# Two-layer hybrid trunk: delta-rule and windowed attention, linear recurrence, MLPs

A Trainium2 kernel in raw Bass, and a series of changes to it. Each change is traced through the code, then its result is given.

The kernel streams weight pairs from HBM through four `raw` slots; the scalar engine copies each into a high part `wH`, and the vector engine subtracts to get the low part `wL`. The tensor engine multiplies both parts with split activations into one of two PSUM sets, and `copy_low` and `add_parts` join the partial products. Pool adds squares for the norms, applies the level masks and issues most side loads, while the even layer mixes delta-rule heads with attention and the odd layer runs gates and `tensor_tensor_scan`. Buffers of separate phases share SBUF through `ExitStack` scopes. All order between engines comes from counted semaphores, and `link` makes an engine wait for its own instruction before it uses the output.

## The inputs

The reference program's inputs, by name, type and shape:

~~~text
x: float32 [1, 256, 2048]
norm_g: float32 [2, 4, 2048]
w_in_even: float32 [1, 2048, 5648]
w_out_even: float32 [1, 2048, 2048]
attn_sinks: float32 [1, 16]
rel_bias: float32 [32, 16]
gdn_conv_w: float32 [1, 4, 3072]
gdn_a_log: float32 [1, 8]
gdn_dt_bias: float32 [1, 8]
gdn_norm_g: float32 [1, 128]
w_in_odd: float32 [1, 2048, 4096]
w_out_odd: float32 [1, 2048, 2048]
rec_conv_w: float32 [1, 4, 2048]
rec_conv_b: float32 [1, 2048]
lru_gate_w: float32 [1, 2, 8, 256, 256]
lru_gate_b: float32 [1, 2, 2048]
lru_lambda: float32 [1, 2048]
w_up: float32 [2, 2048, 8192]
w_down: float32 [2, 8192, 2048]
~~~

## The kernel

This version passes the check below. Parts that the changes do not touch are left out, as marked.

~~~python
from contextlib import ExitStack
import concourse.bass as bass
from concourse import mybir
import numpy as np
ALU = mybir.AluOpType
ACT = mybir.ActivationFunctionType
AXX = mybir.AxisListType.X
F32 = mybir.dt.float32
F32R = mybir.dt.float32r
P = 128
T = 256
D = 2048
KT = D // P
EPS = 1e-6
NEG = -1e30
HEADS_A, KV_HEADS, DH = 16, 4, 64
HEADS_B = 8
C = 128
NCH = T // C
HG = 4
FF = 4 * D
LRU_C = 8.0
PAIR = 2
BW = 512
SLOTS = 4
BT = BW // P
EVEN_QKV, EVEN_GATE, EVEN_ATT = 6, 2, 3
PP_IN = D // (P * PAIR)
MLP_PARTS = 2
HT = FF // P // MLP_PARTS
UP_BLOCKS = HT // BT
PP_DOWN = HT // PAIR
MLP_PAIRS = MLP_PARTS * (UP_BLOCKS * PP_IN + (D // BW) * PP_DOWN)
PAIRS_EVEN_IN = (EVEN_QKV + EVEN_GATE + EVEN_ATT) * PP_IN
PAIRS_OUT = (D // BW) * PP_IN
PAIRS_ODD = 4 * PP_IN + 4 * (2 + PP_IN)
TOTAL_PAIRS = PAIRS_EVEN_IN + PAIRS_OUT + MLP_PAIRS + PAIRS_ODD + PAIRS_OUT + MLP_PAIRS
COL_G = 0
COL_CONVB = COL_G + 8 * KT
COL_GN = COL_CONVB + 4 * 24
COL_RCW = COL_GN + 1
COL_RCB = COL_RCW + 4 * KT
COL_GB = COL_RCB + KT
COL_LAM = COL_GB + 2 * KT
NCOLS = COL_LAM + KT
REL = 384
LEVELS = 7
K_ID, K_ONES, K_TRI = 0, P, 2 * P
K_LEV = 3 * P
NCONST = K_LEV + LEVELS * P
# ... lines 51 to 68 left out
def trunk(nc, x_d, stream_d, ba_d, cols_d, rows_d, rel_bias_d, const_d, onehot_d, out_d):
    bias_rows_d = nc.dram_tensor("bias_rows", (P, HEADS_A, REL), F32).ap()
    with ExitStack() as ctx:
        def sb(name, shape, dt=F32, where=ctx):
            return where.enter_context(nc.sbuf_tensor(name, shape, dt))
        sems = {}
        def S(name):
            if name not in sems:
                sems[name] = ctx.enter_context(nc.semaphore(name))
            return sems[name]
        ps = ctx.enter_context(nc.psum_tensor("ps", [P, 8, 512], F32))
# ... lines 80 to 86 left out
        con = sb("con", [P, NCONST])
        r_pre = sb("r_pre", [P, T])
        r_post = sb("r_post", [P, T])
        ssq = sb("ssq", [P, BT, T])
        sq = sb("sq", [P, BT, T])
        ident, ones, tri = (con[:, k:k + P] for k in (K_ID, K_ONES, K_TRI))
        def g_col(layer, which, k):
            c0 = COL_G + (layer * 4 + which) * KT
            return cols[:, c0 + k:c0 + k + 1]
        eps_col = sb("eps_col", [P, 1])[:, 0:1]
        even = ExitStack()
        qkv = sb("qkv", [P, 24, T], where=even)
        gate = sb("gate", [P, HEADS_B, T], where=even)
        att = sb("att", [P, 12, T], where=even)
        ba_w = sb("ba_w", [P, KT, 16], where=even)
        ba_s = sb("ba_s", [P, KT, 2, 16], F32R, where=even)
        with ExitStack() as tmp:
            zp = sb("zp", [P, BT, T + 3], where=tmp)
            cv = sb("cv", [P, BT, T], where=tmp)
        with ExitStack() as tmp:
# ... lines 107 to 114 left out
            X = sb("X", [P, NCH, HG, C], where=tmp)
            XT = sb("XT", [P, NCH, HG, C], where=tmp)
# ... lines 117 to 120 left out
        MT = kb[:, :, :].rearrange("p h (c t) -> p c h t", c=NCH)
# ... lines 122 to 139 left out
            av = sb("av", [P, 2, 2, T], where=tmp)
            qv = sb("qv", [P, 2, 2, T], where=tmp)
            hv = sb("hv", [P, BT, T], where=tmp)
            ge = sb("ge", [P, BT, T], where=tmp)
            lc = sb("lc", [P, 8, KT], where=tmp)
        with ExitStack() as tmp:
            hid = sb("hid", [P, HT, 2, T], F32R, where=tmp)
            y = sb("y", [P, KT, T], where=tmp)
            ev = sb("ev", [P, BT, T], where=tmp)
        def MT4(c, h):
            return kb[:, :, :].rearrange("p h (c t) -> p (h c) t", c=NCH)[:, HG * c + h]
        UPS = {"up00": 0, "up01": 1, "up10": 2, "up11": 3}
        SECOND = {"down01": 0, "down11": 1}
        block = ctx.enter_context(nc.Block())
        starts, pair0, block0 = {}, 0, 0
        for name, blocks, pairs in (("even_in", 11, PAIRS_EVEN_IN), ("even_out", 4, PAIRS_OUT),
                                    ("up00", UP_BLOCKS, UP_BLOCKS * PP_IN), ("down00", 4, 4 * PP_DOWN),
                                    ("up01", UP_BLOCKS, UP_BLOCKS * PP_IN), ("down01", 4, 4 * PP_DOWN),
                                    ("odd_x", 4, 4 * PP_IN), ("odd_g", 12, 4 * (2 + PP_IN)),
                                    ("odd_out", 4, PAIRS_OUT),
                                    ("up10", UP_BLOCKS, UP_BLOCKS * PP_IN), ("down10", 4, 4 * PP_DOWN),
                                    ("up11", UP_BLOCKS, UP_BLOCKS * PP_IN), ("down11", 4, 4 * PP_DOWN)):
# ... lines 162 to 166 left out
            def __init__(self, eng, sem):
                self.eng, self.sem, self.n = eng, sem, 0
            def link(self, ins):
                ins.then_inc(self.sem, 1)
                self.n = self.n + 1
                self.eng.wait_ge(self.sem, self.n)
# ... lines 173 to 179 left out
        def rep(ap, n):
            return ap.unsqueeze(len(ap.shape)).to_broadcast(list(ap.shape) + [n])
        def tokens(ap):
            return ap.unsqueeze(1).to_broadcast([P, BT, T])
        def tiles(buf, i, n=BT):
            return buf[:, n * i:n * i + n] if isinstance(i, int) else buf[:, bass.ds(n * i, n)]
        def one(buf, i):
            return buf[:, i] if isinstance(i, int) else buf[:, bass.ds(i, 1)].rearrange("p o t -> p (o t)")
        def col(i):
            return cols[:, i:i + 1] if isinstance(i, int) else cols[:, bass.ds(i, 1)]
        def chunked(ap):
            return ap.rearrange("p h (c t) -> p c h t", c=NCH)
        STATS = {"even_pre": 0, "even_post": 1, "mlp0_pre": 2, "mlp0_post": 3,
                 "odd_pre": 4, "odd_post": 5, "mlp1_pre": 6, "mlp1_post": 7}
        PRES = {"even": 0, "mlp0": 1, "odd": 2, "mlp1": 3}
        LAYER = {"even": 0, "mlp0": 0, "odd": 1, "mlp1": 1}
        WHICH = {"even": 0, "mlp0": 2, "odd": 0, "mlp1": 2}
        lam = cols[:, COL_LAM:COL_LAM + KT]
        @block.sync
        def _(sp):
            sp.dma_start(cols[:, :], cols_d).then_inc(S("cols_in"), 16)
            for i in range(4):
                sp.dma_start(x[:, 4 * i:4 * i + 4], x_d[:, 4 * i:4 * i + 4]).then_inc(S(f"x_in{i}"), 16)
            for i in range(SLOTS):
                sp.dma_start(raw[:, i], stream_d[i]).then_inc(S(f"raw_in{i}"), 16)
            with sp.Fori(1, TOTAL_PAIRS // SLOTS) as q:
                for i in range(SLOTS):
                    sp.wait_ge(S("lo_ready"), SLOTS * (q - 1) + i + 1)
                    sp.dma_start(raw[:, i], stream_d[bass.ds(SLOTS * q + i, 1)].rearrange("o p n -> (o p) n")
                                 ).then_inc(S(f"raw_in{i}"), 16)
            for i in range(4):
                sp.wait_ge(S("x_ready"), 12 + i + 1)
                sp.dma_start(out_d[:, 4 * i:4 * i + 4], x[:, 4 * i:4 * i + 4]).then_inc(S("out_stored"), 16)
            sp.wait_ge(S("out_stored"), 64)
        @block.gpsimd
        def _(pool):
            pool.dma_start(con[:, :], const_d).then_inc(S("con_in"), 16)
            pool.dma_start(ba_w[:, :, :], ba_d).then_inc(S("ba_in"), 16)
            def add_squares(name):
                m = STATS[name]
                for i in range(1, 4):
                    pool.wait_ge(S("squared"), 4 * m + i + 1)
                    if i > 1:
                        pool.wait_ge(S("squares_added"), 3 * m + i - 1)
                    nc.gpsimd.tensor_tensor(ssq[:, :, :], ssq[:, :, :], sq[:, :, :], ALU.add
                                            ).then_inc(S("squares_added"), 1)
            add_squares("even_pre")
            pool.wait_ge(S("even_in_done"), 1)
            pool.dma_start(rows[:, :], rows_d).then_inc(S("rows_in"), 16)
            for g in range(2):
                for l in range(LEVELS):
                    if l == 0:
                        pool.wait_ge(S("at_ready"), g + 1)
                    else:
                        pool.wait_ge(S("p_ready"), 2 * (LEVELS * g + l))
                    if l == 1:
                        pool.wait_ge(S("xt0_ready"), g + 1)
                    mask = con[:, K_LEV + l * P:K_LEV + (l + 1) * P].unsqueeze(1).to_broadcast([P, 2 * HG, C])
                    nc.gpsimd.tensor_tensor(kb[:, :, :].rearrange("p h (c t) -> p (h c) t", c=NCH),
                                            At[:, :, :, :].rearrange("p c h t -> p (c h) t"), mask, ALU.mult
                                            ).then_inc(S("mt_ready"), 1)
            pool.wait_ge(S("gdn_done"), 1)
            pool.dma_start(rows_a[:, :], rows_d).then_inc(S("rows_a_in"), 16)
            pool.dma_start(rel_sb[:, :], rel_bias_d).then_inc(S("rel_in"), 16)
            pool.dma_start(oh_sb[:, :], onehot_d).then_inc(S("rel_in"), 16)
            for j in range(2):
                pool.dma_start(ksw[DH * j:DH * j + DH, :, :], att[DH * (1 - j):DH * (1 - j) + DH, 8:10, :]
                               ).then_inc(S("ksw_in"), 16)
            pool.wait_ge(S("brow_ready"), 1)
            pool.dma_start(bias_rows_d.rearrange("p h m -> h p m"),
                           brow[:, :].unsqueeze(1).to_broadcast([HEADS_A, P, REL])).then_inc(S("bias_stored"), 16)
            pool.wait_ge(S("bias_stored"), 16)
            skew = bass.AP(bias_rows_d.tensor, T - 1 - C, [[HEADS_A * REL - 1, P], [REL, HEADS_A], [1, T]])
            pool.dma_start(bias[:, :, :], skew).then_inc(S("bias_in"), 16)
            for name in list(STATS)[1:]:
                add_squares(name)
        @block.scalar
        def _(act):
            chain = Chain(act, S("act_chain"))
            ACTIVATE = nc.scalar.activation
            def split(q, i):
                s = i % SLOTS
                act.wait_ge(S(f"raw_in{s}"), 16 * (q + i // SLOTS) + 16)
                act.wait_ge(S("slots_free"), SLOTS * q + i + 1)
                ACTIVATE(wH[:, s], raw[:, s].rearrange("p (k n) -> p k n", k=PAIR), ACT.Copy
                         ).then_inc(S("hi_ready"), 1)
            def splits(q, i, a, b):
                for k in range(a, b):
                    split(q, i + SLOTS + k)
            def copy_low(q, done, B, s):
                act.wait_ge(S("slots_free"), SLOTS * q + done + SLOTS)
                ACTIVATE(lowp[:, s], ps[:, 4 * s:4 * s + 4, T:2 * T], ACT.Copy).then_inc(S("low_copied"), 1)
            def square(name, i, src):
                m = STATS[name]
                if i == 0 and m > 0:
                    act.wait_ge(S("sum_ready"), m)
                if i > 1:
                    act.wait_ge(S("squares_added"), 3 * m + i - 1)
                elif i == 1 and m > 0:
                    act.wait_ge(S("squares_added"), 3 * m)
                ACTIVATE(ssq[:, :, :] if i == 0 else sq[:, :, :], src, ACT.Square).then_inc(S("squared"), 1)
            def std(name, out, s):
                m = STATS[name]
                act.wait_ge(S("sum_ready"), m + 1)
                if name.endswith("_post") is False and m > 0:
                    pass
                ACTIVATE(out[:, :], ps[:, 4 * s + 3, 0:T], ACT.Sqrt, scale=1.0 / D, bias=eps_col
                         ).then_inc(S("std_ready"), 1)
# ... lines 288 to 303 left out
            def even_block(b, q, s, func_out_of_previous):
                splits(q, 0, 0, 3)
                func_out_of_previous()
                splits(q, 0, 3, PP_IN)
                copy_low(q, PP_IN, b, s)
            def silu(b, out):
                act.wait_ge(S("preact_ready"), b + 1)
                ACTIVATE(out, cv[:, :, :], ACT.Silu).then_inc(S("silu_done"), 1)
# ... lines 312 to 315 left out
            def two(i):
                for u in range(2):
                    b = 2 * i + 2 + u
                    even_block(b, 2 * b, u, lambda: silu(b - 1, qkv[:, bass.ds(4 * b - 4, 4)]))
# ... lines 320 to 333 left out
            for i in range(4):
                if i > 0:
                    act.wait_ge(S("qk_sums"), i)
                ACTIVATE(sq[:, :, :], qkv[:, 4 * i:4 * i + 4, :], ACT.Square).then_inc(S("qk_squared"), 1)
            act.wait_ge(S("qk_sums"), 4)
            ACTIVATE(qkr[:, :, :], ps[:, 2, 0:32].rearrange("p (c n) -> p c n", c=2), ACT.Sqrt, bias=eps_col
                     ).then_inc(S("qk_std"), 1)
            act.wait_ge(S("ba_ready"), 1)
            ACTIVATE(tok[:, 5, :], tok[:, 3, :], ACT.Exp, scale=-1.0).then_inc(S("beta_exp"), 1)
            ACTIVATE(tok[:, 6, :], tok[:, 7, :], ACT.Exp, scale=-1.0).then_inc(S("alpha_exp"), 1)
            act.wait_ge(S("rows_in"), 16)
            ACTIVATE(tok[:, 12, 0:8], rows[:, 8:16], ACT.Exp).then_inc(S("alog_exp"), 1)
            act.wait_ge(S("gam_ready"), 1)
            ACTIVATE(tok[:, 16, :], tok[:, 14, :], ACT.Exp).then_inc(S("egam"), 1)
            ACTIVATE(tok[:, 17, :], tok[:, 15, :], ACT.Exp).then_inc(S("edec"), 1)
            for g in range(2):
                act.wait_ge(S("rows_ready"), g + 1)
                if g > 0:
                    act.wait_ge(S("o_ready"), 2 * g)
                ACTIVATE(qd[:, :, :], ps[:, 4:8, 256:512], ACT.Exp).then_inc(S("egrow"), 1)
                act.wait_ge(S("diff_ready"), g + 1)
                ACTIVATE(dec[:, :, :, :], dec[:, :, :, :], ACT.Exp).then_inc(S("dec_exp"), 1)
# ... lines 356 to 372 left out
                ACTIVATE(At[:, :, :, :], ps[:, 4:6, :].rearrange("p c (h t) -> p c h t", h=HG), ACT.Sqrt,
                         scale=1.0 / C, bias=eps_col).then_inc(S("o_std"), 1)
                act.wait_ge(S("o_gated"), g + 1)
                for h in range(HG):
# ... lines 377 to 396 left out
            def to_y(name, b, q, pairs, s, last):
                splits(q, 0, 0, pairs if not last else pairs - SLOTS)
                copy_low(q, pairs, 0, s)
            def out_phase(phase, name, pairs, q0, s0, squares=True, ends=False):
                for b in range(4):
                    q = q0 + b * pairs // SLOTS
                    splits(q, 0, 0, pairs - SLOTS if ends and b == 3 else pairs)
                    copy_low(q, pairs, 0, (s0 + b) % 2)
                    if squares:
                        if phase in SECOND:
                            act.wait_ge(S("y_ready"), 4 * SECOND[phase] + b + 1)
                        else:
                            act.wait_ge(S("sets_free"), starts[phase][1] + b + 3)
                        square(name + "_post", b, y[:, 4 * b:4 * b + 4])
                if squares:
                    std(name + "_post", r_post, 0)
            def up_phase(phase, name):
                q0, B0 = starts[phase][0] // SLOTS, starts[phase][1]
                n0 = UPS[phase] * UP_BLOCKS
                def block_(b, s):
                    splits(q0 + 2 * b, 0, 0, PP_IN)
                    copy_low(q0 + 2 * b, PP_IN, 0, s)
                    if isinstance(b, int) and b == 0 and UPS[phase] % 2 == 0:
                        std(name + "_pre", r_pre, 1 - s)
                    act.wait_ge(S("relu_done"), n0 + b + 1)
                    ACTIVATE(tiles(hid, b)[:, :, 0, :], ev[:, :, :], ACT.Copy).then_inc(S("hidH"), 1)
                s0 = B0 % 2
                block_(0, s0)
                block_(1, 1 - s0)
                def two_(i):
                    for u in range(2):
                        block_(2 * i + 2 + u, (s0 + u) % 2)
                fori(act, chain, UP_BLOCKS // 2 - 1, 0, two_)
            def phase_args(phase):
                return starts[phase][0] // SLOTS, starts[phase][1] % 2
            out_phase("even_out", "even", PP_IN, *phase_args("even_out"))
            def mlp(l, name, ends):
                operand(name)
                up_phase(f"up{l}0", name)
                out_phase(f"down{l}0", name, PP_DOWN, *phase_args(f"down{l}0"), squares=False)
                up_phase(f"up{l}1", name)
                out_phase(f"down{l}1", name, PP_DOWN, *phase_args(f"down{l}1"), ends=ends)
# ... lines 439 to 443 left out
            for b in range(4):
# ... lines 445 to 449 left out
                act.wait_ge(S("xb_ready"), b + 1)
                ACTIVATE(xbs[:, 4 * b:4 * b + 4, 0, :], xb[:, 4 * b:4 * b + 4], ACT.Copy).then_inc(S("xbH"), 1)
            q0, B0 = starts["odd_g"][0] // SLOTS, starts["odd_g"][1]
            def gates(it, q, i0, sA, n):
                splits(q, i0, 0, 1)
                copy_low(q, i0 + 1, 0, sA)
                splits(q, i0 + 1, 0, 1)
                copy_low(q, i0 + 2, 0, 1 - sA)
                i1 = i0 + 2
                splits(q, i1, 0, 1)
                for u in range(2):
                    act.wait_ge(S("sets_free"), B0 + 3 * it + u + 3)
                    for j in range(4):
                        c_ = lc[:, j // 2, bass.ds(4 * it + 2 * u + j % 2, 1)]
                        ACTIVATE(gt[:, u, j], gt[:, u, j], ACT.Exp, scale=-1.0, bias=c_).then_inc(S("gate_exp"), 1)
                splits(q, i1, 1, 3)
                act.wait_ge(S("gate_sig"), it + 1)
                for u in range(2):
                    for j in range(2):
                        c_ = lc[:, 2, bass.ds(4 * it + 2 * u + j, 1)]
                        ACTIVATE(th[:, u, j], gt[:, u, j], ACT.Tanh, scale=c_)
                        ACTIVATE(av[:, u, j], gt[:, u, j], ACT.Exp, scale=c_).then_inc(S("a_ready"), 1)
                act.wait_ge(S("a_ready"), 4 * it + 4)
                ACTIVATE(qv[:, :, :, :], av[:, :, :, :], ACT.Square).then_inc(S("a_squared"), 1)
                splits(q, i1, 3, 5)
                act.wait_ge(S("q_ready"), it + 1)
                ACTIVATE(qv[:, :, :, :], qv[:, :, :, :], ACT.Sqrt, scale=-1.0).then_inc(S("q_sqrt"), 1)
                splits(q, i1, 5, 8)
                copy_low(q, i1 + PP_IN, 0, sA)
                act.wait_ge(S("ge_ready"), it + 1)
                ACTIVATE(ge[:, :, :], ge[:, :, :], ACT.Gelu_apprx_tanh).then_inc(S("gelu_done"), 1)
                act.wait_ge(S("hg_ready"), it + 1)
                ACTIVATE(tiles(xbs, it)[:, :, 0, :], hv[:, :, :], ACT.Copy).then_inc(S("hgH"), 1)
            def two_gates(i):
                gates(2 * i, q0 + 5 * i, 0, B0 % 2, 0)
                gates(2 * i + 1, q0 + 5 * i, 10, (B0 + 1) % 2, 0)
            fori(act, chain, 2, 0, two_gates)
            out_phase("odd_out", "odd", PP_IN, *phase_args("odd_out"))
            mlp(1, "mlp1", True)
        @block.vector
        def _(dve):
            chain = Chain(dve, S("dve_chain"))
            link = chain.link
            V = nc.vector
            nc.vector.memset(eps_col, EPS).then_inc(S("eps_ready"), 1)
            dve.sem_inc(S("slots_free"), SLOTS)
            dve.sem_inc(S("sets_free"), 2)
            nc.vector.memset(zp[:, :, 0:3], 0.0)
            def split(q, i):
                s = i % SLOTS
                dve.wait_ge(S("hi_ready"), SLOTS * q + i + 1)
                V.tensor_tensor(wL[:, s], raw[:, s].rearrange("p (k n) -> p k n", k=PAIR), wH[:, s].bitcast(F32),
                                ALU.subtract).then_inc(S("lo_ready"), 1)
            def splits(q, i, a, b):
                for k in range(a, b):
                    split(q, i + SLOTS + k)
            def add_parts(out, B, s):
                dve.wait_ge(S("low_copied"), B + 1)
                V.tensor_tensor(out, ps[:, 4 * s:4 * s + 4, 0:T], lowp[:, s], ALU.add).then_inc(S("sets_free"), 1)
                dve.wait_ge(S("sets_free"), B + 3)
            def rstd(name, buf):
                dve.wait_ge(S("std_ready"), STATS[name] + 1)
                link(V.reciprocal(buf[:, :], buf[:, :]))
# ... lines 513 to 518 left out
            def post(name):
# ... lines 520 to 529 left out
                dve.wait_ge(S("x_ready"), 4 * n + 4)
            def convolve(buf, out, tap_col, k0, bias_col=None):
                for tap in range(4):
                    for j in range(BT):
# ... lines 534 to 544 left out
                return last
            def log1p(w_, z, p, e, out):
                link(V.tensor_scalar_add(w_, e, 2.0))
                link(V.reciprocal(w_, w_))
# ... lines 549 to 558 left out
            def even_block(b, q, s):
                splits(q, 0, 0, PP_IN)
                if not isinstance(b, int) or b < EVEN_QKV:
                    add_parts(zp[:, :, 3:3 + T], b, s)
                    if isinstance(b, int) and b == 0:
                        rstd("even_pre", r_pre)
                    link(V.tensor_tensor(zp[:, :, 3:3 + T], zp[:, :, 3:3 + T], tokens(r_pre[:, :]), ALU.mult))
                    if not isinstance(b, int) or b > 0:
                        dve.wait_ge(S("silu_done"), b)
                    convolve(zp, cv, lambda tap: COL_CONVB + tap * 24, 4 * b).then_inc(S("preact_ready"), 1)
                elif b < EVEN_QKV + EVEN_GATE:
                    dve.wait_ge(S("silu_done"), b)
                    add_parts(cv[:, :, :], b, s)
                    V.tensor_tensor(cv[:, :, :], cv[:, :, :], tokens(r_pre[:, :]), ALU.mult
                                    ).then_inc(S("preact_ready"), 1)
                else:
                    part = att[:, 4 * (b - 8):4 * (b - 8) + 4]
                    add_parts(part, b, s)
                    link(V.tensor_tensor(part, part, tokens(r_pre[:, :]), ALU.mult))
            even_block(0, 0, 0)
            even_block(1, 2, 1)
            def two(i):
                for u in range(2):
                    b = 2 * i + 2 + u
                    even_block(b, 2 * b, u)
            fori(dve, chain, 2, 2 * 4, two)
            for b in range(6, 11):
                even_block(b, 2 * b, b % 2)
            dve.wait_ge(S("silu_done"), 8)
            dve.sem_inc(S("even_in_done"), 1)
            dve.wait_ge(S("baH_ready"), 1)
            V.tensor_tensor(ba_s[:, :, 1, :], ba_w[:, :, :], ba_s[:, :, 0, :].bitcast(F32), ALU.subtract
                            ).then_inc(S("baL_ready"), 1)
            ch = lambda i: tok[:, i, :].rearrange("p (c h) -> p c h", c=NCH)
            ab = tok[:, 9:11, :]
            dve.wait_ge(S("ba_low"), 1)
            dve.wait_ge(S("ba_std"), 1)
            link(V.tensor_tensor(ab, ps[:, 0, 0:64].rearrange("p (c n) -> p c n", c=2)[:, :, 0:16], tok[:, 0:2, :],
                                 ALU.add))
# ... lines 598 to 603 left out
            link(V.tensor_scalar(tok[:, 7, :], tok[:, 4, :], -1.0, None, ALU.mult))
            V.tensor_tensor(tok[:, 7, :], tok[:, 7, :], tok[:, 4, :], ALU.max).then_inc(S("ba_ready"), 1)
            dve.wait_ge(S("beta_exp"), 1)
            link(V.tensor_scalar_add(tok[:, 5, :], tok[:, 5, :], 1.0))
# ... lines 608 to 617 left out
            link(V.tensor_tensor(ch(13), ch(11), a_pos, ALU.mult))
            V.tensor_scalar(tok[:, 13, :], tok[:, 13, :], -1.0, None, ALU.mult).then_inc(S("g_ready"), 1)
            dve.wait_ge(S("gam_mm"), 1)
            link(V.tensor_copy(tok[:, 14, :], ps[:, 3, 0:16]))
            V.tensor_tensor(tok[:, 15, :], ps[:, 3, 16:32], tok[:, 14, :], ALU.subtract).then_inc(S("gam_ready"), 1)
            dve.wait_ge(S("egam"), 1)
            link(V.tensor_tensor(tok[:, 18, :], tok[:, 16, :], tok[:, 5, :], ALU.mult))
            dve.wait_ge(S("edec"), 1)
            hcols = lambda i, c, g: rep(tok[:, i, 8 * c + HG * g:8 * c + HG * g + HG], C)
            for g in range(2):
                qg, kg = qkv[:, HG * g:HG * g + HG], qkv[:, 8 + HG * g:8 + HG * g + HG]
                dve.wait_ge(S("rows_ready"), g + 1)
                link(V.tensor_tensor(kg, kg, ps[:, 0:4, 256:512], ALU.mult))
                link(V.tensor_tensor(qg, qg, ps[:, 0:4, 0:256], ALU.mult))
                dve.wait_ge(S("egrow"), g + 1)
                V.tensor_tensor(kb[:, :, :], kg, ps[:, 4:8, 0:256], ALU.mult)
                for c in range(NCH):
                    for h in range(HG):
                        last = V.tensor_scalar(dec[:, c, h], ps[:, 4 + h, 256 + C * c:256 + C * c + C],
                                               tok[:, 14, 8 * c + HG * g + h:8 * c + HG * g + h + 1], 0.0,
                                               ALU.subtract, ALU.min)
                last.then_inc(S("diff_ready"), 1)
                link(V.tensor_tensor(qd[:, :, :], qd[:, :, :], qg, ALU.mult))
                dve.wait_ge(S("dec_exp"), g + 1)
                link(V.tensor_tensor(dec[:, :, :, :].rearrange("p c h t -> p (c h) t"),
                                     dec[:, :, :, :].rearrange("p c h t -> p (c h) t"),
                                     tri.unsqueeze(1).to_broadcast([P, 2 * HG, C]), ALU.mult))
                dve.wait_ge(S("kt_ready"), g + 1)
                bank = lambda b: ps[:, b, :].rearrange("p (h t) -> p h t", h=HG)
                V.tensor_tensor(kd[:, :, :], bank(0), hcols(17, 0, g), ALU.mult)
                V.tensor_tensor(kbe[:, :, :], bank(1), hcols(18, 1, g), ALU.mult)
                V.tensor_tensor(vb[:, 0], bank(2), hcols(5, 0, g), ALU.mult)
# ... lines 650 to 674 left out
                V.tensor_tensor(XT[:, :, :, :], XT[:, :, :, :], At[:, :, :, :], ALU.mult).then_inc(S("o_gated"), 1)
                for h in range(HG):
                    dve.wait_ge(S("msH_ready"), HG * g + h + 1)
                    k = 8 + HG * g + h
                    last = V.scalar_tensor_tensor(out=xs[:, k, 1, :].rearrange("p (c t) -> p c t", c=NCH),
                                                  in0=XT[:, :, h, :], scalar=cols[:, COL_GN:COL_GN + 1],
                                                  in1=xs[:, k, 0, :].rearrange("p (c t) -> p c t", c=NCH).bitcast(F32),
                                                  op0=ALU.mult, op1=ALU.subtract)
                link(last)
            dve.sem_inc(S("gdn_done"), 1)
            dve.wait_ge(S("bias_in"), 16)
            V.memset(bias[:, :, 0:DH], NEG)
            V.memset(bias[0:DH, :, 3 * DH:4 * DH], NEG)
            link(V.memset(bias[DH:P, :, DH:2 * DH], NEG))
            dve.wait_ge(S("rows_a_in"), 16)
            for kv in range(KV_HEADS):
                hs = slice(4 * kv, 4 * kv + 4)
                dve.wait_ge(S("scores"), 4 * kv + 4)
                if kv > 0:
# ... lines 694 to 703 left out
                link(V.tensor_scalar(sm[:, 1, :], sm[:, 0, :], -1.0, None, ALU.mult))
                V.tensor_tensor(v2(4), v2(1), sink, ALU.add).then_inc(S("max_ready"), 1)
                dve.wait_ge(S("exp_done"), 9 * kv + 9)
                link(V.tensor_tensor(sm[:, 5, :], sm[:, 2, :], sm[:, 3, :], ALU.add))
# ... lines 708 to 715 left out
            dve.wait_ge(S("aL_ready"), 8)
            def out_phase(phase, pairs, part=0, ends=False):
                q0, B0 = starts[phase][0] // SLOTS, starts[phase][1]
                for b in range(4):
                    s = (B0 + b) % 2
                    splits(q0 + b * pairs // SLOTS, 0, 0, pairs - SLOTS if ends and b == 3 else pairs)
                    dst = y[:, 4 * b:4 * b + 4]
                    add_parts(dst if part == 0 else ev[:, :, :], B0 + b, s)
                    if part == 1:
                        V.tensor_tensor(dst, dst, ev[:, :, :], ALU.add).then_inc(S("y_ready"), 1)
                        dve.wait_ge(S("y_ready"), 4 * SECOND[phase] + b + 1)
            def up_phase(phase, name):
                q0, B0 = starts[phase][0] // SLOTS, starts[phase][1]
                n0 = UPS[phase] * UP_BLOCKS
                def block_(b, s):
                    splits(q0 + 2 * b, 0, 0, PP_IN)
                    add_parts(ev[:, :, :], B0 + b, s)
                    if isinstance(b, int) and b == 0 and UPS[phase] % 2 == 0:
                        rstd(name + "_pre", r_pre)
                    link(V.tensor_tensor(ev[:, :, :], ev[:, :, :], tokens(r_pre[:, :]), ALU.mult))
                    V.scalar_tensor_tensor(out=ev[:, :, :], in0=ev[:, :, :], scalar=0.0, in1=ev[:, :, :],
                                           op0=ALU.max, op1=ALU.mult).then_inc(S("relu_done"), 1)
                    dve.wait_ge(S("hidH"), n0 + b + 1)
                    V.tensor_tensor(tiles(hid, b)[:, :, 1, :], ev[:, :, :], tiles(hid, b)[:, :, 0, :].bitcast(F32),
                                    ALU.subtract).then_inc(S("hidL"), 1)
                s0 = B0 % 2
                block_(0, s0)
                block_(1, 1 - s0)
                def two_(i):
                    for u in range(2):
                        block_(2 * i + 2 + u, (s0 + u) % 2)
                fori(dve, chain, UP_BLOCKS // 2 - 1, 2, two_)
# ... lines 748 to 769 left out
            for b in range(4):
# ... lines 771 to 776 left out
                dst = xb[:, 4 * b:4 * b + 4]
                convolve(zpo, dst, lambda tap: COL_RCW + tap * KT, 4 * b, COL_RCB).then_inc(S("xb_ready"), 1)
                dve.wait_ge(S("xbH"), b + 1)
                V.tensor_tensor(xbs[:, 4 * b:4 * b + 4, 1, :], dst, xbs[:, 4 * b:4 * b + 4, 0, :].bitcast(F32),
                                ALU.subtract).then_inc(S("xbL"), 1)
            qg0, Bg0 = starts["odd_g"][0] // SLOTS, starts["odd_g"][1]
            def gates(it, q, i0, sA):
                B = Bg0 + 3 * it
                splits(q, i0, 0, 1)
                add_parts(gt[:, 0], B, sA)
                splits(q, i0 + 1, 0, 1)
                add_parts(gt[:, 1], B + 1, 1 - sA)
                i1 = i0 + 2
                splits(q, i1, 0, 1)
                dve.wait_ge(S("gate_exp"), 8 * it + 8)
                link(V.tensor_scalar_add(gt[:, :, :, :], gt[:, :, :, :], 1.0))
                V.reciprocal(gt[:, :, :, :], gt[:, :, :, :]).then_inc(S("gate_sig"), 1)
                dve.wait_ge(S("gate_sig"), it + 1)
                splits(q, i1, 1, 3)
                xt = tiles(xb, it).rearrange("p (u j) t -> p u j t", u=2)
                link(V.tensor_tensor(xt, xt, gt[:, :, 2:4, :], ALU.mult))
                dve.wait_ge(S("a_squared"), it + 1)
                V.scalar_tensor_tensor(out=qv[:, :, :, :], in0=qv[:, :, :, :], scalar=1.0, in1=th[:, :, :, :],
                                       op0=ALU.add, op1=ALU.mult).then_inc(S("q_ready"), 1)
                splits(q, i1, 3, 5)
                dve.wait_ge(S("q_sqrt"), it + 1)
                link(V.tensor_tensor(xt, xt, qv[:, :, :, :], ALU.mult))
                for j in range(4):
                    last = V.tensor_tensor_scan(hv[:, j], av[:, j // 2, j % 2],
                                                one(xb, 4 * it + j), 0.0, ALU.mult, ALU.add)
                    if j == 1:
                        splits(q, i1, 5, 6)
                link(last)
                splits(q, i1, 6, 8)
                add_parts(ge[:, :, :], B + 2, sA)
                V.tensor_tensor(ge[:, :, :], ge[:, :, :], tokens(r_pre[:, :]), ALU.mult).then_inc(S("ge_ready"), 1)
                dve.wait_ge(S("gelu_done"), it + 1)
                V.tensor_tensor(hv[:, :, :], hv[:, :, :], ge[:, :, :], ALU.mult).then_inc(S("hg_ready"), 1)
                dve.wait_ge(S("hgH"), it + 1)
                V.tensor_tensor(tiles(xbs, it)[:, :, 1, :], hv[:, :, :], tiles(xbs, it)[:, :, 0, :].bitcast(F32),
                                ALU.subtract).then_inc(S("hgL"), 1)
            def two_gates(i):
                gates(2 * i, qg0 + 5 * i, 0, Bg0 % 2)
                gates(2 * i + 1, qg0 + 5 * i, 10, (Bg0 + 1) % 2)
# ... lines 821 to 825 left out
        def _(pe):
            MM = nc.tensor.matmul
            chain = Chain(pe, S("pe_chain"))
            def pair(q, i, s, k0, operand, first, last, ready=None):
                slot = i % SLOTS
                pe.wait_ge(S("lo_ready"), SLOTS * q + i + 1)
                for kk in range(PAIR):
                    k = k0 + kk
                    if ready is not None:
                        ready(k)
                    xhl = operand[:, k] if isinstance(k, int) else operand[:, bass.ds(k, 1)].rearrange("p o a t -> p (o a) t")
                    for j in range(BT):
                        MM(ps[:, 4 * s + j, :], wH[:, slot, kk, j * P:(j + 1) * P], xhl,
                           start=first and kk == 0, stop=False)
                        mm = MM(ps[:, 4 * s + j, 0:T], wL[:, slot, kk, j * P:(j + 1) * P], xhl[:, 0, :],
                                start=False, stop=last and kk == PAIR - 1)
                mm.then_inc(S("slots_free"), 1)
            def whole_block(q, i0, B, s, pairs, operand, ready=None, stat=None, k0=0):
                pe.wait_ge(S("sets_free"), B + 1)
                for p in range(pairs):
                    if stat is not None and p == pairs - 1:
                        sums(stat, 1 - s)
                    pair(q, i0 + p, s, k0 + PAIR * p, operand, p == 0, p == pairs - 1, ready)
            def sums(name, s):
                m = STATS[name]
                pe.wait_ge(S("squares_added"), 3 * m + 3)
                for j in range(BT):
                    mm = MM(ps[:, 4 * s + 3, 0:T], ones, ssq[:, j], start=j == 0, stop=j == BT - 1)
                mm.then_inc(S("sum_ready"), 1)
            def behind_norm(phase, name, blocks, body_rest):
                pass
            xs_ready = lambda name: (lambda k: pe.wait_ge(S("xL_ready"), KT * PRES[name] + k + 1))
# ... lines 858 to 860 left out
            def two(i):
                whole_block(4 * i + 2, 0, 2 * i + 1, 1, PP_IN, xs)
                whole_block(4 * i + 4, 0, 2 * i + 2, 0, PP_IN, xs)
            fori(pe, chain, 5, 0, two)
            pe.wait_ge(S("baL_ready"), 1)
            pe.wait_ge(S("even_in_done"), 1)
            for c in range(NCH):
                for k in range(KT):
# ... lines 869 to 883 left out
            MM(ps[:, 3, 0:16], tri, tok[:, 13, :], start=True, stop=True)
            MM(ps[:, 3, 16:32], ones, tok[:, 13, :], start=True, stop=True).then_inc(S("gam_mm"), 1)
            pe.wait_ge(S("gam_ready"), 1)
            for g in range(2):
# ... lines 888 to 906 left out
                mm.then_inc(S("kt_ready"), 1)
                pe.wait_ge(S("egrow"), g + 1)
                for h in range(HG):
                    u = HG * g + h
# ... lines 911 to 971 left out
            for kv in range(KV_HEADS):
# ... lines 973 to 989 left out
                for hh in range(4):
# ... lines 991 to 996 left out
                    if hh % 2 == 1:
                        mm.then_inc(S("att_o"), 1)
            def out_phase(phase, pairs, operand, ready, stat=None):
                q0, B0 = starts[phase][0] // SLOTS, starts[phase][1]
                s0 = B0 % 2
                def two_(i):
                    for u in range(2):
                        b = 2 * i + u
                        whole_block(q0 + b * (pairs // SLOTS), 0, B0 + b, (s0 + u) % 2, pairs, operand, ready)
                fori(pe, chain, 2, 0, two_)
                if stat is not None:
                    sums(stat, 0)
            def behind(phase, name, blocks):
                q0, B0 = starts[phase][0] // SLOTS, starts[phase][1]
                s0 = B0 % 2
# ... lines 1012 to 1014 left out
                def two_(i):
                    for u in range(2):
                        b = 2 * i + 2 + u
                        whole_block(q0 + 2 * b, 0, B0 + b, (s0 + u) % 2, PP_IN, xs)
                fori(pe, chain, blocks // 2 - 1, 0, two_)
            def up_rest(phase):
                q0, B0 = starts[phase][0] // SLOTS, starts[phase][1]
                s0 = B0 % 2
                def two_(i):
                    for u in range(2):
                        b = 2 * i + u
                        whole_block(q0 + 2 * b, 0, B0 + b, (s0 + u) % 2, PP_IN, xs)
                fori(pe, chain, UP_BLOCKS // 2, 0, two_)
            def hid_ready(phase):
                return lambda k: pe.wait_ge(S("hidL"), UPS[phase] * UP_BLOCKS + k // BT + 1) if k % BT == 0 else None
            def mlp(l, name):
                behind(f"up{l}0", name, UP_BLOCKS)
                out_phase(f"down{l}0", PP_DOWN, hid, hid_ready(f"up{l}0"))
                up_rest(f"up{l}1")
                out_phase(f"down{l}1", PP_DOWN, hid, hid_ready(f"up{l}1"), name + "_post")
            pe.wait_ge(S("msH_ready"), 8)
            pe.wait_ge(S("aL_ready"), 8)
            out_phase("even_out", PP_IN, xs, None, "even_post")
            mlp(0, "mlp0")
            behind("odd_x", "odd", 4)
            qg0, Bg0 = starts["odd_g"][0] // SLOTS, starts["odd_g"][1]
            pe.wait_ge(S("xbL"), 4)
            def gates(it, q, i0, sA):
                B = Bg0 + 3 * it
                whole_block(q, i0, B, sA, 1, xbs, k0=4 * it)
                whole_block(q, i0 + 1, B + 1, 1 - sA, 1, xbs, k0=4 * it + 2)
                whole_block(q, i0 + 2, B + 2, sA, PP_IN, xs)
            def two_gates(i):
                gates(2 * i, qg0 + 5 * i, 0, Bg0 % 2)
                gates(2 * i + 1, qg0 + 5 * i, 10, (Bg0 + 1) % 2)
            fori(pe, chain, 2, 0, two_gates)
            pe.wait_ge(S("hgL"), 4)
            out_phase("odd_out", PP_IN, xbs, None, "odd_post")
            mlp(1, "mlp1")
def kernel(**inputs):
# ... lines 1055 to 1057 left out
    def by_tile(w):
        return w.reshape(-1, P).T
    def stream(w):
        k, n = w.shape
        return w.reshape(k // (PAIR * P), PAIR, P, n // BW, BW).transpose(3, 0, 2, 1, 4).reshape(-1, P, PAIR * BW)
# ... lines 1063 to 1069 left out
    def mlp(l):
        for h in range(MLP_PARTS):
            f = slice(h * HT * P, (h + 1) * HT * P)
            parts.append(stream(a["w_up"][l][:, f]))
            parts.append(stream(a["w_down"][l][f]))
# ... lines 1075 to 1080 left out
    arrays = {
# ... lines 1082 to 1086 left out
        "row_params": np.tile(np.concatenate([a["gdn_dt_bias"][0], a["gdn_a_log"][0], a["attn_sinks"][0]]), (P, 1)),
# ... lines 1088 to 1094 left out
    args = [nc.dram_tensor(n, v.shape, mybir.dt.from_np(v.dtype), kind="ExternalInput").ap()
            for n, v in arrays.items()]
    args.append(nc.dram_tensor("out_t", (P, KT, T), F32, kind="ExternalOutput").ap())
# ... lines 1098 to 1101 left out
~~~

## The check

Each version is built for the chip and then run in the instruction-level simulator with its race detector on. The run must end, and the outputs must be finite and agree with the reference within bounds. A version can fail by a data race (a PSUM bank conflict among them), a semaphore race, a deadlock, NaN or inf, wrong values, a read of memory that it has not written, or a refusal by the build. The simulator fills memory that was never written with NaN and refuses most reads of bytes that still belong to an earlier tile.

## Change 1, to the kernel above

~~~diff
--- before.py
+++ after.py
@@ -637,6 +637,7 @@
                                                tok[:, 14, 8 * c + HG * g + h:8 * c + HG * g + h + 1], 0.0,
                                                ALU.subtract, ALU.min)
                 last.then_inc(S("diff_ready"), 1)
+                dve.wait_ge(S("egrow"), g + 1)
                 link(V.tensor_tensor(qd[:, :, :], qd[:, :, :], qg, ALU.mult))
                 dve.wait_ge(S("dec_exp"), g + 1)
                 link(V.tensor_tensor(dec[:, :, :, :].rearrange("p c h t -> p (c h) t"),
@@ -681,7 +682,7 @@
                                                   in1=xs[:, k, 0, :].rearrange("p (c t) -> p c t", c=NCH).bitcast(F32),
                                                   op0=ALU.mult, op1=ALU.subtract)
                 link(last)
-            dve.sem_inc(S("gdn_done"), 1)
+            V.memset(sq[:, 0, 0:1], 0.0).then_inc(S("gdn_done"), 1)
             dve.wait_ge(S("bias_in"), 16)
             V.memset(bias[:, :, 0:DH], NEG)
             V.memset(bias[0:DH, :, 3 * DH:4 * DH], NEG)
~~~

The change adds a wait on `egrow` before the product into `qd`, and it raises `gdn_done` from a one-column `memset` of `sq` instead of a bare `sem_inc`. Two things are to be checked: whether every other engine's access to `sq` is ordered before or after that `memset`, and whether `gdn_done` rises only after the accesses that the transfers waiting on it must follow.

Pool reads `sq` in the `even_pre` adds. `sums` waits for `squares_added` 3, `std` for `sum_ready` 1, and the vector engine's `rstd("even_pre", r_pre)` for `std_ready` 1. The scalar engine writes four q/k squares into `sq` and passes `act.wait_ge(S("qk_sums"), 4)` before the `Exp` that raises `egrow`; the vector engine has waited for `egrow` 2. These accesses precede the `memset`.

The next printed writer is `square` for `even_post`, held until `sets_free` counts an `even_out` `add_parts`. That sum is issued behind `dve.wait_ge(S("bias_in"), 16)`, whose transfer Pool issues after `pool.wait_ge(S("gdn_done"), 1)`. The `memset` has therefore finished, and the square overwrites all of `sq`.

In front of the `memset` stands `link(last)`, which waits for the last read of `XT`, itself behind `msH_ready` 8. The increment is attached to the `memset` and fires on its completion, no earlier than the `sem_inc` that it replaces, raising `gdn_done` to the 1 that Pool awaits. The added `egrow` wait repeats the value already passed before the `kb` product.

Verdict: it passes the check.

Result: the version passed the check.

## Change 2, to the kernel above

~~~diff
--- before.py
+++ after.py
@@ -93,7 +93,6 @@
         def g_col(layer, which, k):
             c0 = COL_G + (layer * 4 + which) * KT
             return cols[:, c0 + k:c0 + k + 1]
-        eps_col = sb("eps_col", [P, 1])[:, 0:1]
         even = ExitStack()
         qkv = sb("qkv", [P, 24, T], where=even)
         gate = sb("gate", [P, HEADS_B, T], where=even)
@@ -146,6 +145,7 @@
             hid = sb("hid", [P, HT, 2, T], F32R, where=tmp)
             y = sb("y", [P, KT, T], where=tmp)
             ev = sb("ev", [P, BT, T], where=tmp)
+        eps_col = sb("eps_col", [P, 1])[:, 0:1]
         def MT4(c, h):
             return kb[:, :, :].rearrange("p h (c t) -> p (h c) t", c=NCH)[:, HG * c + h]
         UPS = {"up00": 0, "up01": 1, "up10": 2, "up11": 3}
@@ -637,6 +637,7 @@
                                                tok[:, 14, 8 * c + HG * g + h:8 * c + HG * g + h + 1], 0.0,
                                                ALU.subtract, ALU.min)
                 last.then_inc(S("diff_ready"), 1)
+                dve.wait_ge(S("egrow"), g + 1)
                 link(V.tensor_tensor(qd[:, :, :], qd[:, :, :], qg, ALU.mult))
                 dve.wait_ge(S("dec_exp"), g + 1)
                 link(V.tensor_tensor(dec[:, :, :, :].rearrange("p c h t -> p (c h) t"),
~~~

The change allocates `eps_col` after the scoped buffers instead of before them, and adds a wait on `egrow` before the product into `qd`. Two things are to be checked: whether the bytes of `eps_col` are written by no scoped buffer while `EPS` is still needed, and whether the scalar engine raises `egrow` to `g + 1` without needing anything the vector engine issues after the new wait.

`qkv` to `ba_s` take 47 KiB per partition, and `hid`, `y` and `ev` take 84. Beside them live `x`, `xs`, `raw`, `wH` and `wL` with 96, which makes 227 KiB. The SBUF page of the Trainium skill gives 224, so `even` is released before `hid` is allocated. The new `eps_col` line stands after the last scope has closed too, and allocation resumes where the released region begins; its first buffer is now `qkv`.

`EPS` is written once, by the first vector `memset`. Later the scalar engine squares `qkv[:, 4 * i:4 * i + 4, :]` from i = 0, so the first tiles of `qkv` hold block outputs by then. The `Sqrt` into `qkr` follows with `bias=eps_col`. It reads bytes that now belong to `qkv`: an activation in place of 1e-6, on a chip as well.

The added wait repeats `dve.wait_ge(S("egrow"), g + 1)`, which the same engine has passed before the `kb` product. No printed line lowers the count, so that place holds. The read of `eps_col` is what breaks.

Verdict: it reads memory that it has not written, or goes out of bounds.

Result: the version read memory that it had not written, or went out of bounds.

~~~text
RuntimeError: Attempt to read data for sbuf tensor eps_col (id: 62) accessed memory that's potentially conflicting with
  - qkv (line 73, 
~~~

## Change 3, on top of change 1

~~~diff
--- before.py
+++ after.py
@@ -93,7 +93,6 @@
         def g_col(layer, which, k):
             c0 = COL_G + (layer * 4 + which) * KT
             return cols[:, c0 + k:c0 + k + 1]
-        eps_col = sb("eps_col", [P, 1])[:, 0:1]
         even = ExitStack()
         qkv = sb("qkv", [P, 24, T], where=even)
         gate = sb("gate", [P, HEADS_B, T], where=even)
@@ -146,10 +145,12 @@
             hid = sb("hid", [P, HT, 2, T], F32R, where=tmp)
             y = sb("y", [P, KT, T], where=tmp)
             ev = sb("ev", [P, BT, T], where=tmp)
+        small = sb("small", [P, 2])
+        eps_col, eps_col2 = small[:, 0:1], small[:, 1:2]
         def MT4(c, h):
             return kb[:, :, :].rearrange("p h (c t) -> p (h c) t", c=NCH)[:, HG * c + h]
         UPS = {"up00": 0, "up01": 1, "up10": 2, "up11": 3}
-        SECOND = {"down01": 0, "down11": 1}
+        YS = {"even_out": 0, "down01": 1, "odd_out": 2, "down11": 3}
         block = ctx.enter_context(nc.Block())
         starts, pair0, block0 = {}, 0, 0
         for name, blocks, pairs in (("even_in", 11, PAIRS_EVEN_IN), ("even_out", 4, PAIRS_OUT),
@@ -403,10 +404,7 @@
                     splits(q, 0, 0, pairs - SLOTS if ends and b == 3 else pairs)
                     copy_low(q, pairs, 0, (s0 + b) % 2)
                     if squares:
-                        if phase in SECOND:
-                            act.wait_ge(S("y_ready"), 4 * SECOND[phase] + b + 1)
-                        else:
-                            act.wait_ge(S("sets_free"), starts[phase][1] + b + 3)
+                        act.wait_ge(S("y_ready"), 4 * YS[phase] + b + 1)
                         square(name + "_post", b, y[:, 4 * b:4 * b + 4])
                 if squares:
                     std(name + "_post", r_post, 0)
@@ -458,7 +456,7 @@
                 i1 = i0 + 2
                 splits(q, i1, 0, 1)
                 for u in range(2):
-                    act.wait_ge(S("sets_free"), B0 + 3 * it + u + 3)
+                    act.wait_ge(S("gate_sum"), 2 * it + u + 1)
                     for j in range(4):
                         c_ = lc[:, j // 2, bass.ds(4 * it + 2 * u + j % 2, 1)]
                         ACTIVATE(gt[:, u, j], gt[:, u, j], ACT.Exp, scale=-1.0, bias=c_).then_inc(S("gate_exp"), 1)
@@ -492,8 +490,8 @@
             link = chain.link
             V = nc.vector
             nc.vector.memset(eps_col, EPS).then_inc(S("eps_ready"), 1)
-            dve.sem_inc(S("slots_free"), SLOTS)
-            dve.sem_inc(S("sets_free"), 2)
+            nc.vector.memset(sq[:, 0, 0:1], 0.0).then_inc(S("slots_free"), SLOTS)
+            nc.vector.memset(sq[:, 0, 0:1], 0.0).then_inc(S("sets_free"), 2)
             nc.vector.memset(zp[:, :, 0:3], 0.0)
             def split(q, i):
                 s = i % SLOTS
@@ -585,7 +583,7 @@
             for b in range(6, 11):
                 even_block(b, 2 * b, b % 2)
             dve.wait_ge(S("silu_done"), 8)
-            dve.sem_inc(S("even_in_done"), 1)
+            V.memset(tok[:, 19, :], 0.0).then_inc(S("even_in_done"), 1)
             dve.wait_ge(S("baH_ready"), 1)
             V.tensor_tensor(ba_s[:, :, 1, :], ba_w[:, :, :], ba_s[:, :, 0, :].bitcast(F32), ALU.subtract
                             ).then_inc(S("baL_ready"), 1)
@@ -629,7 +627,6 @@
                 dve.wait_ge(S("rows_ready"), g + 1)
                 link(V.tensor_tensor(kg, kg, ps[:, 0:4, 256:512], ALU.mult))
                 link(V.tensor_tensor(qg, qg, ps[:, 0:4, 0:256], ALU.mult))
-                dve.wait_ge(S("egrow"), g + 1)
                 V.tensor_tensor(kb[:, :, :], kg, ps[:, 4:8, 0:256], ALU.mult)
                 for c in range(NCH):
                     for h in range(HG):
@@ -723,8 +720,9 @@
                     dst = y[:, 4 * b:4 * b + 4]
                     add_parts(dst if part == 0 else ev[:, :, :], B0 + b, s)
                     if part == 1:
-                        V.tensor_tensor(dst, dst, ev[:, :, :], ALU.add).then_inc(S("y_ready"), 1)
-                        dve.wait_ge(S("y_ready"), 4 * SECOND[phase] + b + 1)
+                        link(V.tensor_tensor(dst, dst, ev[:, :, :], ALU.add))
+                    if phase in YS:
+                        V.memset(eps_col2, 0.0).then_inc(S("y_ready"), 1)
             def up_phase(phase, name):
                 q0, B0 = starts[phase][0] // SLOTS, starts[phase][1]
                 n0 = UPS[phase] * UP_BLOCKS
@@ -785,8 +783,10 @@
                 B = Bg0 + 3 * it
                 splits(q, i0, 0, 1)
                 add_parts(gt[:, 0], B, sA)
+                V.memset(eps_col2, 0.0).then_inc(S("gate_sum"), 1)
                 splits(q, i0 + 1, 0, 1)
                 add_parts(gt[:, 1], B + 1, 1 - sA)
+                V.memset(eps_col2, 0.0).then_inc(S("gate_sum"), 1)
                 i1 = i0 + 2
                 splits(q, i1, 0, 1)
                 dve.wait_ge(S("gate_exp"), 8 * it + 8)
~~~

The change moves `eps_col` into a later-allocated `small`, drops the earlier `egrow` wait, and signals several semaphores, including `y_ready` and `gate_sum`, from small memsets. Two things are to be checked: whether the two opening memsets of `sq` are ordered against the scalar engine's first write of `sq` in `square`, and whether `small` shares no bytes with a scoped buffer used while `EPS` is needed.

The vector stream opens with the `memset` of `eps_col`, then one of `sq[:, 0, 0:1]` that raises `slots_free`, then one of the same column that raises `sets_free`. The version it starts from used `dve.sem_inc` there, which writes no memory. Neither `sq` instruction goes through `link`, and no `wait_ge` stands between them. `square` with m = 0 waits for nothing at i = 1, so it adds no order.

The pair is already unordered on its own engine. The vector page of the Trainium skill says that the drain between two operations is no data-visibility fence, and no semaphore shows that the first write to that column is complete before the second. On a chip both store 0.0, and this pair would leave the same value in either order.

`small` is a second fault. `even` (47 KiB), the last scope (84) and `x`, `xs`, `raw`, `wH` and `wL` (96) exceed 224 KiB, so `even` is released and `small` lies on the start of `qkv`, whose outputs replace `EPS`. Those need a finished input block; the memsets are vector instructions two and three, so the data race on `sq` comes first.

Verdict: it fails with a data race.

Result: the version failed with a data race.

~~~text
RaceCondition: Single-core race (core 0)
WRITE(sq) without proper synchronization with prior op WRITE(sq) which is DVE instruction #2, but this WRITE is only synchronized with DVE instructions through #0.
Prior Instruction I-3357 : DVE Memset out=[dt.float32@sq_set:[[1024, 128], [1, 1]]] mode=Const constant=0  update:S[slots_free]+=4
Current Instruction I-3358 : DVE Memset out=[dt.float32@sq_set:[[1024, 128], [1, 1]]] mode=Const constant=0  update:S[sets_free]+=2
~~~
